# A change to a kernel

A Trainium2 kernel in raw Bass. Each change is traced through the code before it is run; then its result is given, and at the end why.

## The inputs

From the reference program:

~~~python
D_MODEL = 1024
BATCH = 1
SEQ = 512
DEPTH = 1
HEAD_DIM = 64
DSA_HEADS = 8
DIFF_HEADS = 4
DIFF_DIM = 64
IDX_HEADS = 8
IDX_DIM = 64
TOPK_MAX = 256
D_FF = 4 * D_MODEL
ROPE_THETA = 10000.0
EPS = 1e-6
Q_BLOCK = 128
NEG = -1e30
DSA_W = DSA_HEADS * HEAD_DIM
DIFF_W = DIFF_HEADS * 2 * DIFF_DIM
MIX_W = DSA_W + DIFF_W
IN_SIZES = (DSA_W, DSA_W, DSA_W,
            IDX_HEADS * IDX_DIM, IDX_DIM, IDX_HEADS,
            DIFF_W, DIFF_W, DIFF_W)
IN_COLS = int(sum(IN_SIZES))
SPLIT_POINTS = tuple(int(v) for v in np.cumsum(IN_SIZES)[:-1])
f32 = jnp.float32
N_HEADS_ATTN = 8
N_KV_HEADS = 2
HEAD_DIM_ATTN = 64
ATTN_GROUP = N_HEADS_ATTN // N_KV_HEADS
WINDOW = 128
ATTN_BLOCK = WINDOW
N_REL_BUCKETS = 32
REL_MAX_DISTANCE = 128
N_HEADS_MLSTM = 4
HEAD_DIM_MLSTM = 128
MLSTM_CHUNK = 64
CONV_WIDTH = 5
ATTN_Q_W = N_HEADS_ATTN * HEAD_DIM_ATTN
ATTN_KV_W = N_KV_HEADS * HEAD_DIM_ATTN
MLSTM_W = N_HEADS_MLSTM * HEAD_DIM_MLSTM
MLSTM_GATE_W = 2 * 2 * N_HEADS_MLSTM
def setup_inputs(seed=0):
    out = dict(first_inputs(seed))
    for name, value in second_inputs(seed + 1).items():
        if name != "x":
            out[name + "_2"] = value
    return out
def setup_inputs(seed=0):
    import zlib
    import numpy as np
    out = dict(_drawn_inputs(seed))
    spreads = {}
    factors = {'g_post_mix': 2.721,
     'g_pre_mlp': 2.857,
     'g_post_mlp': 2.903,
     'lambda_q1': 8.0,
     'norm1_g_2': 8.0,
     'attn_q_gain_2': 8.0,
     'attn_k_gain_2': 8.0,
     'attn_sink_2': 8.0,
     'rel_bias_table_2': 2.926,
     'mlstm_conv_b_2': 64.0,
     'mlstm_out_gain_2': 8.0,
     'merge_b_2': 8.0,
     'norm2_g_2': 4.714,
     'b_router_group_2': 5.27,
     'b_router_expert_2': 7.163}
    for name, (base, spread) in spreads.items():
        noise = np.random.default_rng([zlib.crc32(name.encode()), seed]).standard_normal(out[name].shape)
        drawn = base * np.exp(spread * noise) if base else spread * noise
        out[name] = __import__('jax').numpy.asarray(drawn.astype(out[name].dtype))
    for name, factor in factors.items():
        out[name] = (out[name] * factor).astype(out[name].dtype)
    return out
~~~

## The kernel

This version passes the check below. Parts that the changes do not touch are left out, as marked.

~~~python
import math
from contextlib import ExitStack
import numpy as np
import concourse.bass as bass
from concourse import mybir
F32 = mybir.dt.float32
I32 = mybir.dt.int32
ALU = mybir.AluOpType
ACT = mybir.ActivationFunctionType
AX = mybir.AxisListType
P = 128
D = 1024
SEQ = 512
NT = SEQ // P
KT = D // P
# ... lines 16 to 25 left out
CONV = 5
DM = 128
MROWS = 36
NE, NG, EPG = 32, 4, 8
# ... lines 30 to 36 stand in the diff
QA, KA, VA, QI, KI, WI, QD, KD, VD = 0, 512, 1024, 1536, 2048, 2112, 2120, 2632, 3144
QA2, KVA2, QM, KM, VM, OM, GM, MG = 0, 512, 768, 1280, 1792, 2304, 2816, 2832
def build(nc, io, out):
    ctx = ExitStack()
    with ctx:
        def sb(name, shape, dt=F32):
            return ctx.enter_context(nc.sbuf_tensor(name, shape, dt))
        def sem(name):
            return ctx.enter_context(nc.semaphore(name))
        ps = ctx.enter_context(nc.psum_tensor("ps", [P, 8, 512], F32))
        W = sb("W", [P, 6 * 4096])
        ring = [W[:, s * 4096:(s + 1) * 4096] for s in range(2)]
        R = W[:, 2 * 4096:]
        expert_w = [[W[:, (3 * s + j) * 4096:(3 * s + j + 1) * 4096] for j in range(3)] for s in (1, 0)]
        x = sb("x", [P, NT, D])
        hT = sb("hT", [P, KT, SEQ])
        mix = sb("mix", [P, NT, D])
        yT = sb("yT", [P, KT, SEQ])
        cbuf = sb("cbuf", [P, 8 * 516])
        stage = sb("stage", [P, 2, D])
        smb = sb("smb", [P, 4, 512])
        ptb = sb("ptb", [P, 2, 512])
        gb = sb("gb", [P, D])
        ident = sb("ident", [P, P])
# ... lines 61 to 64 left out
        gcol = sb("gcol", [P, 6, 8])
        small = sb("small", [P, 640])
        cur = [0]
        def col(n):
            a = cur[0]
            cur[0] += n
            assert cur[0] <= 640
# ... lines 72 to 112 left out
        selr = yT[0:MROWS, 6:8, :].rearrange("p a (r m) -> p (a r) m", m=P)
        onehot = smb[0:NE, 0, :]
# ... lines 115 to 120 stand in the diff
        gateb = sb("gateb", [P, 16])
        sink = sb("sink", [P, 8])
        gqk = sb("gqk", [P, 2])
        mergeb = sb("mergeb", [P, 16])
# ... lines 125 to 132 stand in the diff
        lg = cbuf[:, 0:NT * (NG + NE)].rearrange("p (i c) -> p i c", i=NT)
        msel = cbuf[:, 256:256 + 3 * NT * NE].rearrange("p (q i e) -> p q i e", q=3, i=NT)
# ... lines 135 to 142 left out
        iti = mix[:, 0, 0:P].bitcast(I32)
        rtw = ptb[:, :, :].rearrange("p a b -> p (a b)")
        rcur = [0]
        def work(*shape):
            n = int(np.prod(shape))
            a = rcur[0]
            rcur[0] += n
            assert rcur[0] <= 1024
            v = rtw[:, a:a + n]
            names = "abc"[:len(shape)]
            if len(shape) == 1:
                return v
            return v.rearrange(f"p ({' '.join(names)}) -> p {' '.join(names)}", **dict(zip(names, shape)))
        r_place = work(8)
        r_gm, r_low, r_v1, r_v2, r_dv, r_x2 = (work(NT) for _ in range(6))
        r_gd, r_ge, r_eq4, r_hg = (work(NT, NG) for _ in range(4))
        r_e, r_e2, r_eq8, r_h1, r_h2 = (work(NT, EPG) for _ in range(5))
        r_sel = work(NT, EPG, NG)
        r_off, r_rank, r_row = work(NE), work(NT, NE), work(NT, NE)
        r_ov, r_t, r_cum = work(NE), work(NE), work(NE)
        jw = smb[0:1, 3, :]
# ... lines 164 to 169 left out
        j_le = smb[0:1, 2, 0:MAXJOBS * NE].rearrange("p (j e) -> p j e", e=NE)
        xs = mix[:, 0:2, :]
        ys = mix[:, 2:4, :]
        xsT = yTw[:, 0:16 * BLK].rearrange("p (s k t) -> p s k t", s=2, k=KT)
        hTe = yTw[:, 16 * BLK:24 * BLK].rearrange("p (s k t) -> p s k t", s=2, k=4)
        sg = yTw[:, 24 * BLK:32 * BLK].rearrange("p (s k t) -> p s k t", s=2, k=4)
        yg = [hT[:, :, :].rearrange("p (a c) t -> p a (c t)", a=4), expert_w[0][0].rearrange("p (a c) -> p a c", a=4)]
# ... lines 177 to 179 left out
        w1, w2 = io["w_in"][0], io["w_in_2"][0]
# ... lines 181 to 185 left out
        chunks += [cols_of(io["w_out"][0], 512 * h, 512) for h in range(2)]
# ... lines 187 to 193 left out
        def ring_view(c, k, n):
            return ring[c % 2][:, 0:k * n].rearrange("p (k n) -> p k n", k=k)
        def gates_view(c):
            return ring[c % 2][:, KT * 256:KT * 272].rearrange("p (k n) -> p k n", k=KT)
        const_ready = sem("const_ready")
        zero_ready = sem("zero_ready")
# ... lines 200 to 206 stand in the diff
        dv = sem("dv")
        ac = sem("ac")
        sumsq_done, std_done = sem("sumsq_done"), sem("std_done")
        turn_src, turn_done, turn_evac = sem("turn_src"), sem("turn_done"), sem("turn_evac")
# ... lines 211 to 238 left out
        gate_done, gate_sig, u_done = sem("gate_done"), sem("gate_sig"), sem("u_done")
        logits_done, lg_ready, r_exp, r_exp_done = (
            sem("logits_done"), sem("lg_ready"), sem("r_exp"), sem("r_exp_done"))
        h_store = [sem(f"h_store{s}") for s in range(2)]
        sel_ready, rank_done, slots_ready, y_zero = (
            sem("sel_ready"), sem("rank_done"), sem("slots_ready"), sem("y_zero"))
        wr_load = sem("wr_load")
        fetches = sem("fetches")
        idT_done, ids_ready, job_ready = sem("idT_done"), sem("ids_ready"), sem("job_ready")
        wg_load = [sem(f"wg_load{s}") for s in range(2)]
        wu_load = [sem(f"wu_load{s}") for s in range(2)]
        wd_load = [sem(f"wd_load{s}") for s in range(2)]
# ... lines 251 to 257 left out
        y_gather = [[sem(f"y_gather{c}_{i}") for i in range(NT)] for c in range(2)]
# ... lines 259 to 261 left out
        N_IDX_FROM = len(G1)
        for chunk, dst in ((2, qdT), (3, kdT)):
            G1 += [("rope", chunk, c, dst[:, c, :]) for c in range(4)]
        G1 += [("val", 4, i, vd[:, i, :]) for i in range(NT)]
        for chunk, dst in ((5, qaT), (6, kaT)):
            G1 += [("rope", chunk, c, dst[:, c, :]) for c in range(4)]
# ... lines 268 to 275 left out
        IDX = [(i, h) for i in range(1, NT) for h in range(8)]
        def idx_part(g):
            n = 3 * (g - N_IDX_FROM)
            return list(enumerate(IDX))[n:n + 3] if n >= 0 else []
        IDX_END = N_IDX_FROM + len(IDX) // 3
# ... lines 281 to 323 left out
        for half in range(2):
# ... lines 325 to 334 left out
        T_PRE, T_MIX, T_MLP, T_N1, T_BR, T_N2 = range(6)
# ... lines 336 to 338 left out
        def _(sp):
            for i in range(NT):
                sp.dma_start(x[:, i, :], io["x"][0, i * P:(i + 1) * P, :]).then_inc(x_load[i], 16)
            def load(c, src):
# ... lines 343 to 345 left out
                sp.dma_start(ring_view(c, k, n), src).then_inc(ring_load[c % 2], 16)
# ... lines 347 to 381 left out
            sp.wait_ge(turn_evac, 40)
# ... lines 383 to 389 left out
            for i in range(NT):
                sp.wait_ge(turn_src, 4 * NORM[T_N2] + i + 1)
# ... lines 392 to 412 left out
        def _(pool):
            step = [0]
            def then(ins):
                step[0] += 1
                ins.then_inc(zero_ready, 1)
                pool.wait_ge(zero_ready, step[0])
            for t, v in ((ident, 0.0), (cmask, 0.0), (fmask, 0.0), (ones, 0.0)):
                then(pool.memset(t[:, :], v))
            then(pool.affine_select(out=ident[:, :], in_=ident[:, :], compare_op=ALU.not_equal, fill=1.0,
                                    base=0, pattern=[[-1, P]], channel_multiplier=1))
            then(pool.affine_select(out=cmask[:, 384:512], in_=cmask[:, 384:512], compare_op=ALU.is_ge, fill=NEG,
                                    base=0, pattern=[[-1, P]], channel_multiplier=1))
            then(pool.affine_select(out=fmask[:, :], in_=fmask[:, :], compare_op=ALU.is_ge, fill=NEG,
                                    base=0, pattern=[[1, P]], channel_multiplier=-1))
            for r in range(2):
                then(pool.memset(ones[64 * r:64 * r + 64, 64 * r:64 * r + 64], 1.0))
            then(pool.iota(iti[:, :], pattern=[[1, P]], base=0, channel_multiplier=0))
            then(pool.tensor_copy(iot[:, :], iti[:, :]))
# ... lines 431 to 436 stand in the diff
                           cmask[0:BLK, 0:256].unsqueeze(1).broadcast_to([BLK, 4 * MAXJOBS, 256])).then_inc(y_zero, 16)
            pool.dma_start(gb[:, :], io["g_post_mlp"].partition_broadcast(P).rearrange("p o d -> p (o d)")).then_inc(gb_load, 16)
# ... lines 439 to 441 left out
            for dr in range(2):
                then(pool.affine_select(out=selr[:, 4 * dr:4 * dr + 4, :], in_=selr[:, 4 * dr:4 * dr + 4, :],
                                        compare_op=ALU.not_equal, fill=1.0, base=-32 * dr,
                                        pattern=[[-1, 4], [0, P]], channel_multiplier=1))
# ... lines 446 to 448 left out
            pool.wait_ge(bline_store, 16)
            skew = bass.AP(tensor=l_dram.tensor, offset=P - 1, ap=[[511, P], [P * 512, 8], [1, 3 * P]])
# ... lines 451 to 464 stand in the diff
                pool.wait_ge(h_store[s], 16 * (NT // 2))
            def fetch(e, s):
# ... lines 467 to 495 left out
        def _(pe):
            free_when = {}
            def take(*banks):
                for b in banks:
                    if b in free_when:
                        pe.wait_ge(*free_when.pop(b))
            pe.wait_ge(const_ready, 1)
            turns = [0]
            def turn(n, tiles=range(NT)):
                for i in tiles:
                    src = (mix if n in (T_MIX, T_BR) else None)
                    if n in NORM:
                        pe.wait_ge(turn_src, 4 * NORM[n] + i + 1)
                    elif n == T_MIX:
                        pe.wait_ge(o_evac, 2 * i + 2)
                    else:
                        pe.wait_ge(o_evac, 2 * NT + i + 1)
                        pe.wait_ge(mnorm_done, i + 1)
                    for half in range(2):
                        b = (2 * i + half) % 4
                        take(b)
                        for k in range(4):
                            f = (4 * half + k) * P
                            t = src[:, i, f:f + P] if src is not None else stage[:, i % 2, f:f + P]
                            ins = pe.transpose(ps[:, b, k * P:(k + 1) * P], t, ident[:, :])
                        ins.then_inc(turn_done, 1)
                        turns[0] += 1
                        free_when[b] = (turn_evac, turns[0])
# ... lines 524 to 526 left out
                if c != chunk_seen[0]:
                    pe.wait_ge(ring_load[c % 2], 16 * (c // 2 + 1))
                    chunk_seen[0] = c
# ... lines 530 to 535 stand in the diff
            for g, (kind, c, j, _) in enumerate(G1):
                bank = 4 + g % 4
                use_chunk(c)
                if kind in ("rope", "ki"):
                    ropes += 1
                    n = P if kind == "rope" else HD
                    group(bank, rope_done, ropes)
                    wv = ring_view(c, KT, 512 if kind == "rope" else 72)
                    for k in range(KT):
                        ins = pe.matmul(ps[0:n, bank, :], wv[:, k, j * P:j * P + n], hT[:, k, :],
                                        start=(k == 0), stop=(k == KT - 1))
                elif kind == "val":
                    vals += 1
                    group(bank, val_done, vals)
                    wv = ring_view(c, KT, 512)
                    for k in range(KT):
                        ins = pe.matmul(ps[:, bank, :], hT[:, k, j * P:(j + 1) * P], wv[:, k, :],
                                        start=(k == 0), stop=(k == KT - 1))
                else:
                    group(bank, wi_done, 1)
                    wv = ring_view(c, KT, 72)
                    for i in range(NT):
                        for k in range(KT):
                            ins = pe.matmul(ps[:, bank, 8 * i:8 * i + 8], hT[:, k, i * P:(i + 1) * P],
                                            wv[:, k, HD:72], start=(k == 0), stop=(k == KT - 1))
                ins.then_inc(proj_done, 1)
                if idx_part(g):
                    pe.wait_ge(rope_done, 5)
                    pe.wait_ge(ki_dup, 1)
                    for q, (i, h) in idx_part(g):
                        group(q % 4, relu_done, q + 1)
# ... lines 567 to 569 left out
            def attention(us):
                us = list(us)
                def scores(un):
                    for c, (q, k, _) in enumerate(un["maps"]):
                        m = un["m"] + c
                        group(m % 4, masked, m + 1)
                        pe.matmul(ps[:, m % 4, 0:un["w"]], q, k, start=True, stop=True).then_inc(score_done, 1)
                def turn_probs(un):
# ... lines 578 to 583 left out
                    group(4 + u % 2, pt_ready, u + 1)
                    for k in range(un["w"] // P):
                        ins = pe.transpose(ps[:, 4 + u % 2, k * P:(k + 1) * P], smb[:, m % 4, k * P:(k + 1) * P],
                                           ident[:, :])
                    ins.then_inc(probT_done, 1)
                def values(un):
# ... lines 590 to 592 left out
                    if un["h"] == 0:
                        group(bank, o_evac, un["g"] + 1)
# ... lines 595 to 610 left out
            turn(T_MIX)
            ydone = [0]
            def token_out(c0, nchunk, lhs, when, n):
                for half in range(2):
                    for q in range(nchunk):
                        c = c0 + half * nchunk + q
                        use_chunk(c)
                        for i in range(NT):
# ... lines 619 to 621 left out
                            for k in range(8):
                                ins = pe.matmul(ps[:, bank, :], lhs(8 * q + k, i), ring_view(c, KT, 512)[:, k, :],
                                                start=(q == 0 and k == 0), stop=(q == nchunk - 1 and k == 7))
                            if q == nchunk - 1:
                                ydone[0] += 1
                                ins.then_inc(y_done, 1)
                                free_when[bank] = when(i, half)
                                if half == 1 and i >= 2:
# ... lines 630 to 636 stand in the diff
            take(4, 5, 6, 7)
            with pe.Fori(0, 4) as it:
                for s in range(2):
                    pe.wait_ge(ring_load[s], it * 16 + 16 * ((C_UP + s) // 2 + 1))
                    for j in range(4):
                        f = 4 * s + j
                        pe.wait_ge(up_free, it * 8 + (f + 1))
                        for k in range(KT):
                            ins = pe.matmul(ps[:, 4 + f % 4, :], ring_view(s, KT, 512)[:, k, j * P:(j + 1) * P],
                                            hT[:, k, :], start=(k == 0), stop=(k == KT - 1))
# ... lines 647 to 649 left out
            pe.wait_ge(turn_evac, 32)
# ... lines 651 to 653 left out
            free_when[0] = (bline_ready, 1)
            count = dict(conv=0, vm=0, qn=0, om=0)
            pending = []
            def norm_sums():
# ... lines 658 to 661 left out
                group(b, hstd_done, q)
                pe.matmul(ps[:, b, :], ones[:, :], stage[:, 0, (q % 2) * 512:(q % 2) * 512 + 512],
                          start=True, stop=True).then_inc(ssb_done, 1)
            for g, (kind, c, j) in enumerate(G2):
# ... lines 666 to 668 left out
                if kind == "gates":
                    pe.wait_ge(gates_load, 16)
                    group(bank, gates_raw, 1)
                    for i in range(NT):
                        for k in range(KT):
                            ins = pe.matmul(ps[:, bank, 16 * i:16 * i + 16], hT[:, k, i * P:(i + 1) * P],
                                            gates_view(c)[:, k, :], start=(k == 0), stop=(k == KT - 1))
                elif kind in ("conv", "qnorm", "knorm", "om"):
                    if kind == "conv":
                        count["conv"] += 1
                        group(bank, conv_in, count["conv"])
                    elif kind == "om":
                        count["om"] += 1
                        group(bank, sig_done, count["om"])
# ... lines 683 to 707 left out
            for kind in range(2):
# ... lines 709 to 712 left out
                free_when[kind] = (grow_evac, kind + 1)
# ... lines 714 to 717 left out
            for kind in range(2):
                for i in range(NT):
                    n = kind * NT + i
                    ins = pe.transpose(ps[:, 2, n * MROWS:(n + 1) * MROWS], rows[0:MROWS, kind, i * P:(i + 1) * P],
                                       ident[0:MROWS, 0:MROWS])
# ... lines 723 to 727 left out
            def bcast_m(r):
                h, dr = r // 2, r % 2
                group(4 + r % 2, wexp_done, 7 * (r + 1))
                pe.matmul(ps[:, 4 + r % 2, :], selr[:, dr * 4 + h, :], rows[0:MROWS, 3, :],
                          start=True, stop=True).then_inc(mb_done, 1)
            def qk(h):
                for j in range(NT):
                    group(j, sw_done, 4 * (2 * h + 2))
# ... lines 736 to 738 left out
            def num(r):
                h, dr = r // 2, r % 2
                pe.wait_ge(sw_done, 4 * (r + 1))
                group(6, hsum_done, r + 1)
                group(7, hsum_done, r + 1)
# ... lines 744 to 756 left out
            for r in range(8):
                if r % 2 and r < 7:
                    qk(r // 2 + 1)
# ... lines 760 to 779 stand in the diff
                pe.wait_ge(branch_load, 16 * (half + 1))
                for j in range(4):
                    for br_ in range(2):
                        bank = (2 * bo + br_) % 4
                        group(bank, u_done, bo + 1)
                        for k in range(4):
                            ins = pe.matmul(ps[:, bank, :],
                                            ring[c % 2][:, br_ * 2048 + k * 512 + j * P:br_ * 2048 + k * 512 + (j + 1) * P],
                                            yT[:, 4 * br_ + k, :], start=(k == 0), stop=(k == 3))
                    bo += 1
                    ins.then_inc(y_done, 1)
                ydone[0] += 4
# ... lines 792 to 801 stand in the diff
            ins.then_inc(logits_done, 1)
            pe.wait_ge(sel_ready, 1)
            for i in range(NT):
                for j in range(i + 1):
                    pe.matmul(ps[:, 5, i * NE:(i + 1) * NE], ltri if j == i else allone, msel[:, 2, j, :],
                              start=(j == 0), stop=(j == i))
# ... lines 808 to 818 left out
            def turn_tokens(src, ready_sem):
                for k in range(KT):
                    ins = pe.transpose(ps[:, k // 4, (k % 4) * BLK:(k % 4 + 1) * BLK],
                                       src[:, k * P:(k + 1) * P], ident[0:BLK, 0:BLK])
                ins.then_inc(ready_sem, 1)
            wviews = [[expert_w[s][j].rearrange("p (k n) -> p k n", k=k) for j, k in enumerate((8, 8, 4))] for s in range(2)]
            def products(s, part, bank):
                for j in range(4):
                    for k in range(KT):
                        ins = pe.matmul(ps[:, bank, j * BLK:(j + 1) * BLK], wviews[s][part][:, k, j * P:(j + 1) * P],
                                        xsT[:, s, k, :], start=(k == 0), stop=(k == KT - 1))
# ... lines 830 to 881 left out
        def _(act):
            steps = [0]
            def then(ins):
                steps[0] += 1
                ins.then_inc(ac, 1)
                act.wait_ge(ac, steps[0])
            def bcast(src):
                return src.partition_broadcast(P)
            smalls = []
# ... lines 891 to 915 stand in the diff
            assert len(smalls) == N_SMALL, len(smalls)
            def sumsq(i, src, out_col, done, n_done):
                act.activation(ptb[:, :, :], src, ACT.Square, accum_out=out_col).then_inc(done, 1)
                act.wait_ge(done, n_done)
            def norm(n, i):
# ... lines 921 to 923 left out
                else:
                    act.wait_ge(x_ready, {T_MLP: 0, T_N1: 4, T_N2: 12}[n] + i + 1)
# ... lines 926 to 947 left out
            for g, (kind, _, _, dst) in enumerate(G1):
# ... lines 949 to 961 left out
                elif kind == "val":
                    act.wait_ge(proj_done, g + 1)
                    act.activation(dst, ps[:, bank, :], ACT.Copy).then_inc(val_done, 1)
# ... lines 965 to 971 left out
            def attention(us):
                us = list(us)
                def exps(un):
                    for c in range(len(un["maps"])):
# ... lines 976 to 980 left out
                        row = smb[:, m % 4, 0:un["w"]]
# ... lines 982 to 1012 left out
            with act.Fori(0, 4) as it:
                for f in range(8):
                    act.wait_ge(up_done, it * 8 + (f + 1))
                    act.activation(smb[:, f % 4, :], ps[:, 4 + f % 4, :], ACT.Relu).then_inc(up_relu, 1)
            act.wait_ge(up_free, FT + 4)
            act.dma_start(onehot, io["bucket_onehot"]).then_inc(onehot_load, 16)
            act.dma_start(wmask, io["window_mask"]).then_inc(onehot_load, 16)
            y_norm_then(1, T_N1)
            convs = vms = qn = oms = 0
            def silu(c):
                act.wait_ge(conv_done, c + 1)
                act.activation(qkT[:, c, :], qkT[:, c, :], ACT.Silu, bias=convb[:, c:c + 1]).then_inc(qk_ready, 1)
# ... lines 1025 to 1030 left out
            for g, (kind, _, c) in enumerate(G2):
                g += len(G1)
                bank = 4 + g % 4
                src = ps[:, bank, :]
# ... lines 1035 to 1043 left out
                if kind == "conv":
                    act.activation(convin[:, convs, 2:514], src, ACT.Copy).then_inc(conv_in, 1)
# ... lines 1046 to 1054 left out
                elif kind in ("qnorm", "knorm"):
# ... lines 1056 to 1058 left out
                    act.activation(stage[:, 0, (qn % 2) * 512:(qn % 2) * 512 + 512], src, ACT.Square).then_inc(sq_done, 1)
                    if qn >= 2:
                        head_std(qn - 1)
                elif kind == "va2":
                    act.activation(va2[:, :, :].rearrange("p i c -> p (i c)"), src, ACT.Copy).then_inc(va2_done, 1)
# ... lines 1064 to 1067 left out
                else:
                    act.activation(sigT[:, c, :], src, ACT.Sigmoid).then_inc(sig_done, 1)
# ... lines 1070 to 1089 left out
            for a in range(NT + 1):
                if a < NT:
                    if a >= 2:
                        act.wait_ge(mss_done, a - 1)
                    act.activation(stage[:, a % 2, 0:512], mix[:, a, 512:1024], ACT.Square).then_inc(msq_done, 1)
                if a >= 1:
                    act.wait_ge(mss_done, a)
                    at = 16 + 4 * (a - 1)
                    act.activation(hstd[:, at:at + 4], hss[:, at:at + 4], ACT.Sqrt, bias=epsc[:, 0:1], scale=1.0 / DM
                                   ).then_inc(mstd_done, 1)
            gs = 0
            for half in range(2):
                for br_ in range(2):
                    for j in range(4):
                        bank = 4 + gs % 4
                        gs += 1
                        act.wait_ge(proj_done, len(G1) + len(G2) + gs)
# ... lines 1107 to 1109 left out
                        act.activation(gates[:, br_, j, :], ps[:, bank, :], ACT.Sigmoid, bias=mergeb[:, b_:b_ + 1]
                                       ).then_inc(gate_sig, 1)
# ... lines 1112 to 1151 left out
        def _(dve):
            steps = [0]
            def then(ins):
                steps[0] += 1
                ins.then_inc(dv, 1)
                dve.wait_ge(dv, steps[0])
            def bc(col_, n):
                return col_.unsqueeze(len(col_.shape)).broadcast_to(list(col_.shape) + [n])
            turned = [0]
            def take_turned(n, i):
                for half in range(2):
# ... lines 1163 to 1165 left out
                    src = ps[:, (2 * i + half) % 4, :].rearrange("p (k t) -> p k t", k=4)
                    dst = (yT if n == T_BR else hT)[:, 4 * half:4 * half + 4, i * P:(i + 1) * P]
                    if n == T_N2 or (n == T_BR and half == 0):
                        dve.tensor_copy(dst, src).then_inc(turn_evac, 1)
                    elif n == T_BR:
                        then(dve.tensor_tensor(dst, src, bc(gcol[:, 4, 4:8], P), ALU.mult))
                        dve.tensor_tensor(dst, dst, sigT[:, :, i * P:(i + 1) * P], ALU.mult).then_inc(turn_evac, 1)
                    else:
                        gi = {T_PRE: 0, T_MIX: 1, T_MLP: 2, T_N1: 3}[n]
                        dve.tensor_tensor(dst, src, bc(gcol[:, gi, 4 * half:4 * half + 4], P), ALU.mult
                                          ).then_inc(turn_evac, 1)
            def norm_stage(n, i):
# ... lines 1178 to 1180 left out
                if i >= 2:
                    dve.wait_ge(turn_done, 8 * n + 2 * (i - 2) + 2)
                    if n == T_N2:
                        dve.wait_ge(h_store[i % 2], 16 * (i // 2))
                if n == T_N2:
# ... lines 1186 to 1196 left out
            def add_normed(e, n, i):
# ... lines 1198 to 1204 left out
                                              scalar=rsty[:, q:q + 1], in1=gb[:, :].rearrange("p (a b) -> p a b", a=2),
                                              op0=ALU.mult, op1=ALU.mult))
# ... lines 1207 to 1213 stand in the diff
            for n in range(2):
                then(dve.tensor_tensor_reduce(lam_in[:, 2 * n, :], lam_in[:, 2 * n, :], lam_in[:, 2 * n + 1, :],
# ... lines 1216 to 1220 left out
            def take_steps():
                for i in range(1, NT):
                    row = idx_s[:, i - 1, 0:(i + 1) * P]
                    for q in range(TOPK // 8):
                        then(dve.max(m8, row))
                        then(dve.match_replace(row, m8, row, TAKEN))
                        if q == TOPK // 8 - 1:
                            then(dve.tensor_scalar(dmask[:, i - 1, 0:(i + 1) * P], row, TAKEN, NEG,
# ... lines 1229 to 1232 left out
            for g, (kind, _, _, dst) in enumerate(G1):
                bank = 4 + g % 4
                if kind in ("rope", "ki"):
                    n = P if kind == "rope" else HD
                    d_ = dst if kind == "rope" else kiT[0:HD, :]
# ... lines 1238 to 1247 left out
                if idx_part(g):
                    dve.wait_ge(wi_done, 1)
                    for q, (i, h) in idx_part(g):
                        w = (i + 1) * P
                        dve.wait_ge(relu_done, q + 1)
                        row = idx_s[:, i - 1, 0:w]
                        if h == 0:
                            dve.tensor_scalar(row, rbuf[:, q % 2, 0:w], wi[:, i, h:h + 1], None, ALU.mult
                                              ).then_inc(comb_done, 1)
                        else:
                            dve.wait_ge(comb_done, q)
                            dve.scalar_tensor_tensor(out=row, in0=rbuf[:, q % 2, 0:w], scalar=wi[:, i, h:h + 1],
                                                     in1=row, op0=ALU.mult, op1=ALU.add).then_inc(comb_done, 1)
                        if h == 7:
                            dve.wait_ge(comb_done, q + 1)
                            then(dve.tensor_scalar(row, row, IDX_SCALE, None, ALU.mult))
# ... lines 1264 to 1271 stand in the diff
            def attention(us):
                us = list(us)
                def scores(un):
                    w = un["w"]
                    for c, (_, _, mask) in enumerate(un["maps"]):
# ... lines 1277 to 1280 left out
                        dve.tensor_tensor_reduce(smb[:, m % 4, 0:w], ps[:, m % 4, 0:w], mask, 1.0, LOWEST,
# ... lines 1282 to 1289 left out
                def difference(un):
# ... lines 1291 to 1294 left out
                    a_, b_ = smb[:, m % 4, 0:un["w"]], smb[:, (m + 1) % 4, 0:un["w"]]
# ... lines 1296 to 1298 left out
                def outputs(un):
# ... lines 1300 to 1306 left out
                    dve.tensor_tensor(mix[:, i, 0:512].rearrange("p (h e) -> p h e", h=8),
# ... lines 1308 to 1344 left out
            with dve.Fori(0, 4) as it:
                for f in range(8):
                    dve.wait_ge(up_relu, it * 8 + (f + 1))
                    dve.tensor_tensor(uT[:, bass.ds(it * 8 + f, 1), :], smb[:, f % 4:f % 4 + 1, :],
                                      smb[:, f % 4:f % 4 + 1, :], ALU.mult).then_inc(up_free, 1)
# ... lines 1350 to 1448 left out
            def head_sum(r):
# ... lines 1450 to 1457 left out
                at = slice(512 + h * DM, 512 + (h + 1) * DM)
                for b_ in range(2):
                    dst = mix[:, 2 * b_:2 * b_ + 2, at]
# ... lines 1461 to 1479 left out
            for a in range(NT + 1):
                if a < NT:
                    dve.wait_ge(msq_done, a + 1)
                    at = 16 + 4 * a
                    dve.tensor_reduce(hss[:, at:at + 4], stage[:, a % 2, 0:512].rearrange("p (h e) -> p h e", h=4),
                                      AX.X, ALU.add).then_inc(mss_done, 1)
                if a >= 1:
                    i = a - 1
                    at = 16 + 4 * i
# ... lines 1489 to 1491 left out
                    dve.tensor_tensor(mv, mv, bc(hrs[:, at:at + 4], DM), ALU.mult).then_inc(mnorm_done, 1)
# ... lines 1493 to 1495 left out
            for half in range(2):
                for j in range(4):
                    bo = 4 * half + j
                    dve.wait_ge(y_done, 16 + bo + 1)
                    dve.wait_ge(gate_sig, 8 * half + 4 + j + 1)
# ... lines 1501 to 1504 left out
            def add_half(half, i):
                dve.wait_ge(y_done, 24 + 4 * half + i + 1)
                at = x[:, i, half * 512:(half + 1) * 512]
                dve.tensor_tensor(at, at, ps[:, 2 * i + half, :], ALU.add).then_inc(x_ready, 1)
# ... lines 1509 to 1511 left out
            for a in range(NT + 2):
                if a < NT:
                    add_half(1, a)
                if 0 <= a - 1 < NT:
                    norm_stage(T_N2, a - 1)
                if 0 <= a - 2:
                    take_turned(T_N2, a - 2)
            dve.wait_ge(logits_done, 1)
            nall = NG + NE
            then(dve.tensor_tensor(lg[:, :, :], ps[:, 4, 0:NT * nall].rearrange("p (i c) -> p i c", i=NT),
                                   br[:, :].unsqueeze(1).broadcast_to([P, NT, nall]), ALU.add))
            gl = lg[:, :, 0:NG]
            el = lg[:, :, NG:nall].rearrange("p i (g e) -> p i e g", g=NG)
# ... lines 1525 to 1532 left out
            first_best(gl, NG, r_gm, r_eq4, r_low, r_hg)
            dve.tensor_tensor(r_gd, gl, bc(r_gm, NG), ALU.subtract).then_inc(r_exp, 1)
            then(dve.tensor_tensor(r_sel, el, r_hg.unsqueeze(2).broadcast_to([P, NT, EPG, NG]), ALU.mult))
# ... lines 1536 to 1541 left out
            for c, hot in enumerate((r_h1, r_h2)):
                ins = dve.tensor_tensor(msel[:, c, :, :].rearrange("p i (g e) -> p i g e", g=NG),
                                        r_hg.unsqueeze(3).broadcast_to([P, NT, NG, EPG]),
                                        hot.unsqueeze(2).broadcast_to([P, NT, NG, EPG]), ALU.mult)
# ... lines 1546 to 1548 left out
            then(dve.tensor_reduce(r_gm, r_ge, AX.X, ALU.add))
            then(dve.reciprocal(r_gm, r_gm))
            then(dve.tensor_scalar(r_low, r_x2, 1.0, None, ALU.add))
            then(dve.reciprocal(r_low, r_low))
            then(dve.tensor_tensor(wpos[:, 0, :], r_low, r_gm, ALU.mult))
            then(dve.tensor_tensor(wpos[:, 1, :], wpos[:, 0, :], r_x2, ALU.mult))
            dve.wait_ge(rank_done, 1)
            cnt = ps[:, 5, NT * NE:(NT + 1) * NE]
            then(dve.tensor_scalar(r_ov, cnt, float(BLK), None, ALU.is_gt))
            for k in range(2, NBLK):
                then(dve.tensor_scalar(r_t, cnt, float(k * BLK), None, ALU.is_gt))
# ... lines 1560 to 1567 left out
            then(dve.tensor_scalar(over, ranks, float(BLK), None, ALU.is_ge))
# ... lines 1569 to 1577 left out
            then(dve.tensor_tensor(from_block, bc(rows8, BLOCKS), block_tok[:, 0:1, :].broadcast_to(all_blocks), ALU.is_ge))
# ... lines 1579 to 1581 left out
            for c in range(2):
                at = block_tok[:, NT * c:NT * (c + 1), :]
                dve.tensor_tensor(at, at, bc(tokid[:, :], BLOCKS), ALU.mult)
# ... lines 1585 to 1650 left out
def kernel(**inputs):
# ... lines 1652 to 1654 left out
    arrays, io = {}, {}
    given = {name: np.ascontiguousarray(inputs[name]) for name in _INS}
    for name, a in {**given, **shape_constants()}.items():
        arrays[f"in_{name}"] = a
        io[name] = nc.dram_tensor(f"in_{name}", a.shape, mybir.dt.from_np(a.dtype), kind="ExternalInput").ap()
# ... lines 1660 to 1663 left out
~~~

## The check

Each version is built for the chip and then run in the instruction-level simulator with its race detector on. The run must end, and the outputs must be finite and agree with the reference within bounds. A version can fail by a data race, a semaphore race, a deadlock, NaN or inf, wrong values, a read of memory that it has not written, or a refusal by the build. The simulator fills memory that was never written with NaN and refuses most reads of bytes that still belong to an earlier tile.

## Change 1, to the kernel above

~~~diff
--- before.py
+++ after.py
@@ -30,7 +30,7 @@
 DE = 512
 BLK = 96
 NBLK = -(-SEQ // BLK)
-N_SMALL = 26
+N_SMALL = 15
 MAXJOBS = 2 * SEQ // BLK
 BLOCKS = NE + MAXJOBS
 ROWS = BLOCKS * BLK
@@ -115,6 +115,11 @@
         wmask = smb[0:8, 1, :]
         bline = smb[0:8, 2, :]
         colsb = gw[3].rearrange("p (q i r) -> p q i r", q=2, i=NT)
+        VECS = (("g_pre_mix", "(k p) -> k p"), ("g_pre_mlp", "(k p) -> k p"), ("norm1_g_2", "(k p) -> k p"),
+                ("mlstm_out_gain_2", "h p -> h p"), ("g_diff_sub", "(k p) -> k p"), ("mlstm_conv_b_2", "(k p) -> k p"),
+                ("merge_b_2", "(k p) -> k p"), ("mlstm_conv_w_2", "w (k p) -> (w k) p"))
+        N_VECS = 3 * KT + 4 + 1 + 8 + 16 + 8 * CONV
+        vec_rows = mix[0:N_VECS, 1, 0:P]
         mden = sb("mden", [P, 4, 4])
         convw = sb("convw", [P, 8, CONV])
         convb = sb("convb", [P, 8])
@@ -125,8 +130,7 @@
         btab = sb("btab", [NE, 8])
         yTw = yT[:, :, :].rearrange("p a b -> p (a b)")
         late = 32 * BLK
-        wr = yTw[:, late:late + KT * (NG + NE)].rearrange("p (k e) -> p k e", k=KT)
-        late += KT * (NG + NE)
+        wr = smb[:, 0, 0:KT * (NG + NE)].rearrange("p (k e) -> p k e", k=KT)
         ltri = yTw[:, late:late + P]
         allone = yTw[:, late + P:late + 2 * P]
         br = sb("br", [P, NG + NE])
@@ -200,7 +204,7 @@
         x_load = [sem(f"x_load{i}") for i in range(NT)]
         small_load = sem("small_load")
         gb_load = sem("gb_load")
-        gain_load = sem("gain_load")
+        gain_load, vecs_done, vecs_taken = sem("gain_load"), sem("vecs_done"), sem("vecs_taken")
         ring_load = [sem(f"ring_load{s}") for s in range(2)]
         branch_load, gates_load = sem("branch_load"), sem("gates_load")
         down_used = sem("down_used")
@@ -431,6 +435,7 @@
             then(pool.iota(iti[:, 0:NT], pattern=[[P, NT]], base=0, channel_multiplier=1))
             then(pool.tensor_copy(tokid[:, :], iti[:, 0:NT]))
             pool.memset(gcol[:, 1, 0:4], 1.0).then_inc(const_ready, 1)
+            pool.wait_ge(turn_evac, 8)
             pool.dma_start(gb[:, :], io["g_post_mix"].partition_broadcast(P).rearrange("p o d -> p (o d)")).then_inc(gb_load, 16)
             pool.wait_ge(x_ready, 4)
             pool.dma_start(y_dram[NE * BLK:ROWS, :].rearrange("(s j) (q c) -> s (j q) c", s=BLK, c=256),
@@ -451,14 +456,14 @@
             pool.dma_start(bias, skew).then_inc(bias_load, 16)
             pool.wait_ge(hsum_done, 8)
             pool.dma_start(gb[:, :], io["norm2_g_2"].partition_broadcast(P).rearrange("p o d -> p (o d)")).then_inc(gb_load, 16)
+            for dst, name in ((wr[:, :, 0:NG], "w_router_group_2"), (wr[:, :, NG:NG + NE], "w_router_expert_2")):
+                pool.dma_start(dst, io[name][0].rearrange("(k p) e -> p k e", p=P), allow_slow_non_contiguous=True
+                               ).then_inc(wr_load, 16)
             pool.wait_ge(u_done, 8)
             then(pool.memset(allone, 1.0))
             then(pool.memset(ltri, 0.0))
             then(pool.affine_select(out=ltri, in_=ltri, compare_op=ALU.is_ge, fill=1.0,
                                     base=0, pattern=[[-1, P]], channel_multiplier=1))
-            for dst, name in ((wr[:, :, 0:NG], "w_router_group_2"), (wr[:, :, NG:NG + NE], "w_router_expert_2")):
-                pool.dma_start(dst, io[name][0].rearrange("(k p) e -> p k e", p=P), allow_slow_non_contiguous=True
-                               ).then_inc(wr_load, 16)
             pool.wait_ge(y_zero, 16)
             pool.wait_ge(ids_ready, 1)
             for s in range(2):
@@ -530,6 +535,9 @@
             def group(bank, wait, value):
                 take(bank)
                 free_when[bank] = (wait, value)
+            pe.wait_ge(gain_load, 16 * len(VECS))
+            pe.transpose(ps[:, 7, 0:N_VECS], vec_rows, ident[0:N_VECS, 0:N_VECS]).then_inc(vecs_done, 1)
+            free_when[7] = (vecs_taken, 1)
             turn(T_PRE)
             pe.wait_ge(turn_evac, 8)
             ropes = vals = 0
@@ -630,7 +638,9 @@
                                     turn(n, [i - 2])
                             elif i == NT - 1:
                                 ins.then_inc(down_used, 1)
-                turn(n, [2, 3])
+                turn(n, [2])
+                if n != T_N2:
+                    turn(n, [3])
             pe.wait_ge(turn_evac, 16)
             token_out(C_WO, 1, lambda k, i: hT[:, k, i * P:(i + 1) * P], lambda i, half: (x_ready, i + 1), T_MLP)
             pe.wait_ge(turn_evac, 24)
@@ -760,20 +770,22 @@
                 num(r)
                 if r + 2 < 8:
                     bcast_m(r + 2)
-            turn(T_BR)
-            gs = bo = 0
-            for half in range(2):
+            def merge_gates(half):
                 for br_ in range(2):
                     c = C_MERGE + 3 * half + br_
                     use_chunk(c)
                     for j in range(4):
-                        bank = 4 + gs % 4
-                        gs += 1
-                        group(bank, gate_sig, gs)
+                        gs = 8 * half + 4 * br_ + j
+                        group(4 + gs % 4, gate_sig, gs + 1)
                         for k in range(KT):
-                            ins = pe.matmul(ps[:, bank, :], ring_view(c, KT, 512)[:, k, j * P:(j + 1) * P], hT[:, k, :],
-                                            start=(k == 0), stop=(k == KT - 1))
+                            ins = pe.matmul(ps[:, 4 + gs % 4, :], ring_view(c, KT, 512)[:, k, j * P:(j + 1) * P],
+                                            hT[:, k, :], start=(k == 0), stop=(k == KT - 1))
                         ins.then_inc(proj_done, 1)
+            bo = 0
+            for half in range(2):
+                merge_gates(half)
+                if half == 0:
+                    turn(T_BR)
                 c = C_MERGE + 3 * half + 2
                 pe.wait_ge(turn_evac, 40)
                 use_chunk(c)
@@ -792,10 +804,12 @@
             pe.wait_ge(u_done, 8)
             token_out(C_WO2, 1, lambda k, i: merged[:, k, i * P:(i + 1) * P],
                       lambda i, half: (x_ready, 8 + 4 * half + i + 1), T_N2)
-            pe.wait_ge(turn_evac, 48)
             pe.wait_ge(wr_load, 32)
             take(4, 5, 6, 7)
             for i in range(NT):
+                if i == 2:
+                    turn(T_N2, [3])
+                pe.wait_ge(turn_evac, 40 + 2 * (i + 1))
                 for k in range(KT):
                     ins = pe.matmul(ps[:, 4, i * (NG + NE):(i + 1) * (NG + NE)], hT[:, k, i * P:(i + 1) * P],
                                     wr[:, k, :], start=(k == 0), stop=(k == KT - 1))
@@ -891,25 +905,21 @@
             def small_in(dst, src):
                 smalls.append(dst)
                 act.dma_start(dst, src, allow_slow_non_contiguous=True).then_inc(small_load, 16)
-            act.dma_start(gcol[:, 0, :], io["g_pre_mix"][0].rearrange("(k p) -> p k", p=P), allow_slow_non_contiguous=True
-                          ).then_inc(gain_load, 16)
-            for n, name in ((2, "g_pre_mlp"), (3, "norm1_g_2")):
-                small_in(gcol[:, n, :], io[name][0].rearrange("(k p) -> p k", p=P))
-            small_in(gcol[:, 4, 4:8], io["mlstm_out_gain_2"][0].rearrange("h p -> p h"))
-            small_in(gcol[:, 5, 0:1], io["g_diff_sub"][0].rearrange("(k p) -> p k", p=P))
+            row = 0
+            for name, pattern in VECS:
+                src = io[name][0].rearrange(pattern, p=P)
+                act.dma_start(vec_rows[row:row + src.shape[0], :], src).then_inc(gain_load, 16)
+                row += src.shape[0]
+            assert row == N_VECS
             for n, name in enumerate(("lambda_q1", "lambda_k1", "lambda_q2", "lambda_k2")):
                 small_in(lam_in[:, n, :], bcast(io[name][0]))
             small_in(rope[:, 0, :], io["rope_cos"])
             small_in(rope[:, 1, :], io["rope_sin"])
-            for w in range(CONV):
-                small_in(convw[:, :, w], io["mlstm_conv_w_2"][0, w].rearrange("(k p) -> p k", p=P))
-            small_in(convb[:, :], io["mlstm_conv_b_2"][0].rearrange("(k p) -> p k", p=P))
             small_in(gateb[:, :], bcast(io["mlstm_gate_b_2"][0].rearrange("a b c -> (a b c)")))
             small_in(sink[:, :], bcast(io["attn_sink_2"][0]))
             for h in range(2):
                 small_in(gqk[64 * h:64 * h + 64, 0:1], io["attn_q_gain_2"][0].rearrange("(p o) -> p o", o=1))
                 small_in(gqk[64 * h:64 * h + 64, 1:2], io["attn_k_gain_2"][0].rearrange("(p o) -> p o", o=1))
-            small_in(mergeb[:, :], io["merge_b_2"][0].rearrange("(k p) -> p k", p=P))
             small_in(btab[:, :], io["rel_bias_table_2"])
             small_in(br[:, 0:NG], bcast(io["b_router_group_2"][0]))
             small_in(br[:, NG:NG + NE], bcast(io["b_router_expert_2"][0]))
@@ -1207,7 +1217,13 @@
                 dve.tensor_tensor(x[:, i, :], x[:, i, :], st, ALU.add).then_inc(x_ready, 1)
             dve.wait_ge(const_ready, 1)
             then(dve.memset(epsc[:, :], EPS))
-            dve.wait_ge(gain_load, 16)
+            dve.wait_ge(vecs_done, 1)
+            for dst, at, n in ((gcol[:, 0, :], 0, 8), (gcol[:, 2, :], 8, 8), (gcol[:, 3, :], 16, 8), (gcol[:, 4, 4:8], 24, 4),
+                               (gcol[:, 5, 0:1], 28, 1), (convb[:, :], 29, 8), (mergeb[:, :], 37, 16)):
+                dve.tensor_copy(dst, ps[:, 7, at:at + n])
+            dve.tensor_copy(convw[:, :, :], ps[:, 7, 53:53 + 8 * CONV].rearrange("p (w k) -> p k w", w=CONV)
+                            ).then_inc(vecs_taken, 1)
+            dve.wait_ge(vecs_taken, 1)
             norm(T_PRE)
             dve.wait_ge(small_load, 16 * N_SMALL)
             then(dve.tensor_scalar(gcol[:, 1, 4:8], gcol[:, 5, 0:1].broadcast_to([P, 4]), 1.0 - LAM_INIT, None, ALU.mult))
@@ -1264,8 +1280,8 @@
                             diag = idx_s[:, i - 1, w - P:w]
                             then(dve.scalar_tensor_tensor(out=diag, in0=cmask[:, 384:512], scalar=LOWEST / NEG,
                                                           in1=diag, op0=ALU.mult, op1=ALU.add))
-                if g >= IDX_END:
-                    for _ in range(3):
+                if g >= N_IDX_FROM + 3:
+                    for _ in range(3 if g >= IDX_END else 2):
                         next(steps_left, None)
             for _ in steps_left:
                 pass
~~~

### Trace

**Step 1. Hunks in order.**
- `N_SMALL` goes 26 to 15.
- `VECS`, `N_VECS` and `vec_rows = mix[0:N_VECS, 1, 0:P]` are new.
- `wr` moves from `yTw` to `smb[:, 0, 0:288]`; `ltri` and `allone` drop 288 columns.
- Semaphores `vecs_done` and `vecs_taken` are added.
- Pool waits `turn_evac` 8 before the first `gb` load.
- The two `wr` DMAs move from after `u_done` 8 to after `hsum_done` 8.
- PE gains one transpose into bank 7.
- `token_out` defers tile 3 of `T_N2`.
- `merge_gates(0)` runs before `turn(T_BR)`.
- Logits wait per tile, with the deferred turn at `i == 2`.
- ACT issues 8 row DMAs in place of 12 column ones.
- DVE copies bank 7 into `gcol`, `convb`, `mergeb`, `convw`.
- `take_steps` starts at `N_IDX_FROM + 3`, two per trip.

**Step 2. `N_SMALL`.** Remaining `small_in` calls: 4 lambda, 2 rope, `gateb`, `sink`, 4 for `gqk`, `btab`, 2 for `br`. That is 15, so the assert and `small_load` 240 agree.

**Step 3. Vector rows.** `N_VECS` = 24+4+1+8+16+40 = 93. The DMAs fill rows 0-7, 8-15, 16-23, 24-27, 28, 29-36, 37-52 and 53-92. DVE offsets 0, 8, 16, 24, 28, 29, 37 and 53 match. Is `convw` permuted? The source is `(w k)`, row 53+8w+k; `"p (w k) -> p k w"` gives `convw[:, k, w]`, as the old loop did. All 93 rows are written before the read, because PE waits `gain_load` 128, the full total of 8 DMAs. Partial counts of several DMAs in flight together on one semaphore would be unsafe, but the total is not.

**Step 4. Transpose and copies.** `[93,128]` against `ident[0:93,0:93]` gives `[128,93]` fp32, 372 bytes of bank 7. `ident` is covered by `pe.wait_ge(const_ready, 1)`. DVE reads after `vecs_done` 1. The next PE writer of bank 7 is `group(7, ...)` at g=3, which takes `(vecs_taken, 1)`. Each copy has one PSUM input and 4-byte elements, which is legal. Only the last copy increments; the Trainium skill's PSUM page calls the VectorE queue strict FIFO, and DVE then waits `vecs_taken`, so the same-engine read of `gcol[:, 0, :]` is fenced.

Who else reads these columns? ACT reads `convb` after `conv_done` and `mergeb` after `proj_done`. PE passes `turn_evac` 8, from a DVE past `vecs_taken`, long before. `gcol[:, 5, 0:1]` is read on DVE itself. Does `vec_rows` collide with the Pool's `iti`? That is `mix[:, 0, 0:P]`, another middle index. Later DVE writes of `mix` follow `vecs_done`.

**Step 5. Start-up cycle?** ACT issues its DMAs, PE waits them and `const_ready`, DVE waits PE. Pool's `turn_evac` 8 follows its `const_ready` increment. DVE reaches 8 evacuations through `T_PRE`, which uses `gcol`; `gb` is used in `add_normed`, later. No cycle appears.

**Step 6. `take_steps`.** Row i=1 finishes at q=7. Trip N+2 covers q=6,7,8, so the scale and diagonal come there. Trips N+3 to N+7 take 2 each, 10 steps. Does a step reach row 2 too early? `G1` has 24 trips from `N_IDX_FROM`; `IDX_END` is N+8, leaving 16 trips of 3 = 48 steps, which fits three rows of 16 steps. The `yield` is in unseen lines; on that count step 10 is still in row 1. Row 2 closes at q=15 (trip N+5) and row 3 at q=23 (trip N+7), both before steps 17 and 33.

**Step 7. `wr` in `smb`.** KT*36 = 288 of 512 columns. Slot 0 earlier held `onehot`, relu results and attention rows; all lie before the mLSTM heads, and `hsum_done` 8 comes from DVE after the last `num`. Later printed views, `jw` (slot 3) and `j_le` (slot 2), miss slot 0. Squares for the norms go to `ptb` or `stage`. Lines 1461-1479 and 1501-1504 are left out, so an unseen slot 0 user cannot be excluded. PE waits `wr_load` 32, both DMAs in full. `ltri` now spans 3072-3199 and `allone` 3200-3327 of `yTw`; `sg` ends at 3072, and the writes still follow `u_done` 8.

**Step 8. `merge_gates(0)` before `T_BR`.** Banks 4-7: the last users left `(wexp_done, ...)` on 4 and 5 and `(hsum_done, 8)` on 6 and 7, which `group` takes. For gs=0..3 these waits are used; gs=4 waits `gate_sig` 1, gs=7 waits 4. In half 1, gs=8 waits 5 and gs=15 waits 12. The numbering equals ACT's `gs`, and `proj_done` keeps its order. `hT` still holds `T_N1`; `T_BR` writes `yT`.

Can PE now block itself? At gs=4 it needs ACT's first gate, which follows ACT's `msq` loop, which needs `mss_done` up to 4 from DVE. DVE gives `mss_done` 4 at a=3, and the printed part of that loop has no wait on `T_BR`. If the unseen lines 1493-1495 put `take_turned(T_BR, ...)` inside the loop, DVE would wait on a turn that PE has not issued, a cycle. The loop runs to `NT + 1`, enough for the norm alone, whereas the `T_N2` loop that does interleave runs to `NT + 2`; this points to a take after the loop.

Are the weights loaded? SP's `sp.wait_ge(turn_evac, 40)` stands after lines 347-381, so nothing printed puts it before the `C_MERGE` load. The definition of `gates` is left out. Gate writes used to follow the PE's transposes of `mix` and no longer do; an alias there would race, but no printed line shows one.

**Step 9. `T_BR` and half 1.** `turn(T_BR)` uses banks 0-3, with `sw_done` waits from `qk`. `pe.wait_ge(turn_evac, 40)` still precedes the branch products. `bo` and `u_done` are unchanged.

**Step 10. Deferred tile 3.** `token_out` turns tiles 0 and 1 in half 1, then 2. `take(4,5,6,7)` waits up to `x_ready` 16, so bank 4 is free of `add_half`. Logits i=0 wait `turn_evac` 42, i=1 wait 44. Then `turn(T_N2, [3])` needs `turn_src` tile 3 and banks 2, 3, free at 43 and 44. DVE's `norm_stage` for i=3 waits `turn_done` 40+2+2 = 44, given by tiles 0 and 1. DVE then evacuates tile 2 (46) and tile 3 (48), the waits of i=2 and i=3. There is no cycle.

Does DVE write `hT` under a logits matmul? The columns are those of another tile. Logits groups in bank 4 close one after another in separate columns, and the transposes between them lie in banks 2 and 3. For the other calls of `token_out`, `if n != T_N2` keeps the old turns.

**Step 11. Weighing.** No printed line yields a fault. The likeliest fault would be a hang from the order in step 8, followed by an unseen alias of `gates` or of `smb` slot 0. The riskiest new access is the `wr` load into `smb[:, 0]`, closed on the earlier side by `pool.wait_ge(hsum_done, 8)` and on the reader side by `pe.wait_ge(wr_load, 32)`. The forecast is a pass.

Verdict before the run: it passes the check (chance of passing: 73 in 100).

### Result

The version failed with a data race.

~~~text
RaceCondition: Single-core race (core 0)
READ(yT) without proper synchronization with prior op WRITE(yT) which is Pool instruction #35, but this READ is only synchronized with Pool instructions through #27.
Prior Instruction I-326 :  PL TensorScalarAffineSelect out=[dt.float32@yT_set+3072:[[4096, 128], [1, 128]]] in=[R[Pool_val_1065353216_327], dt.float32@yT_set+3072:[[4096, 128], [1, 128]]] base=0 pattern=[[-1, 128]] channel_multiplier=1 compare_op=AluOpType.is_ge fill_value=nan  update:S[zero_ready]++1
Current Instruction I-3198 :  PE Matmult wait:S[sel_ready]>=1 out=[dt.float32@ps_set+2560:[[4096, 128], [1, 32]]] in=[dt.float32@cbuf_set+512:[[4128, 128], [1, 32]], dt.float32@yT_set+3072:[[4096, 128], [1, 128]]] start_tensor_calc=True stop_tensor_calc=True tile_size=(128, 128) tile_position=(0, 0) 
~~~

## Trying a fix

The PE `Matmult` I-3198, waiting `sel_ready` 1, reads `ltri` (`yT` element 3072 = 32 * 96, width 128), written by I-326, Pool's `affine_select`, Pool instruction #35. PE is ordered only after Pool #27. Before the change Pool issued both `wr` DMAs behind that `affine_select`, which `then` had waited out, so PE's `wr_load` 32 implied `ltri` and `allone`. Hoisting those DMAs to `hsum_done` 8 removed that proof; `zero_ready` reaches only Pool here, and `sel_ready` gates `msel`. The repair needs an edge from the last table write to the rank matmuls. A fresh semaphore depends on no `zero_ready` count with left-out steps. Pool has already waited for the `allone` memset, so the same edge covers the other rank operand. The DMAs stay hoisted.

~~~diff
--- before.py
+++ after.py
@@ -206,4 +206,5 @@
         gb_load = sem("gb_load")
         gain_load, vecs_done, vecs_taken = sem("gain_load"), sem("vecs_done"), sem("vecs_taken")
+        tri_ready = sem("tri_ready")
         ring_load = [sem(f"ring_load{s}") for s in range(2)]
         branch_load, gates_load = sem("branch_load"), sem("gates_load")
@@ -463,6 +464,7 @@
             then(pool.memset(allone, 1.0))
             then(pool.memset(ltri, 0.0))
-            then(pool.affine_select(out=ltri, in_=ltri, compare_op=ALU.is_ge, fill=1.0,
-                                    base=0, pattern=[[-1, P]], channel_multiplier=1))
+            pool.affine_select(out=ltri, in_=ltri, compare_op=ALU.is_ge, fill=1.0,
+                               base=0, pattern=[[-1, P]], channel_multiplier=1).then_inc(tri_ready, 1)
+            pool.wait_ge(tri_ready, 1)
             pool.wait_ge(y_zero, 16)
             pool.wait_ge(ids_ready, 1)
@@ -815,4 +817,5 @@
                                     wr[:, k, :], start=(k == 0), stop=(k == KT - 1))
             ins.then_inc(logits_done, 1)
+            pe.wait_ge(tri_ready, 1)
             pe.wait_ge(sel_ready, 1)
             for i in range(NT):
~~~

`tri_ready` 1 is raised by the finished `affine_select`, itself behind both memsets, so every rank matmul follows them. Pool raises it after `u_done` 8 and before `ids_ready`, so PE waits on nothing that depends on the ranks. One more semaphore is taken, and Pool's `zero_ready` step count shrinks consistently. The remaining risk is a later user of `smb` slot 0 or a hidden dependence on `wr_load` in left-out lines. A pass is likely. Chance of passing: 88 in 100.

The patched version passed the check.

The run confirms that `tri_ready` closes the fault and that nothing else in the check fails; the patched version was not run on a chip. It is a cure with no needless order on PE: the first rank matmul already reads `ltri`, and Pool's new wait replaces the one in `then`. The early `wr` loads stay. That "`sel_ready` gates `msel`" is likely, since its increment is left out. The PE wait could equally stand after the one on `sel_ready`.

## Why change 1 failed

The rule is in the Trainium skill's Architecture page: engines run in parallel and synchronize only through semaphores, and unsynced access to the same memory is a real hazard. Before the change the order was borrowed: a wait meant for the router weights also covered the masks, because Pool issued the loads only after `then` had waited for the mask writes. A chip could be harmed by a stale mask giving wrong ranks (not run).

The trace in hindsight. Step 7 failed. It noted that "the writes still follow `u_done` 8" and checked that the new `ltri` range misses `sg`, but never asked what tells the reader that the writes are done. Step 1 recorded the move of the DMAs, yet no later step listed what their old place had guaranteed. Step 11 then found no fault in any printed line, and named the `wr` load itself as the riskiest new access, not the mask writes that the load used to cover.

The printed code was enough to raise the doubt, though the increment of `sel_ready` is not printed: in the printed lines, no PE wait before the matmul with `ltri if j == i else allone` is tied to a Pool instruction after the mask writes.

Step 6 also used "three rows of 16 steps" and a total of 24 trips; neither the value of `TOPK`, the `yield` nor all of `G1` is printed, so those counts were unsupported. That does not bear on this failure.

To carry over. When an instruction whose semaphore another engine waits on moves earlier in its queue, list every access that it has passed and find what now orders each of them with the other engines' accesses to the same bytes.
